# A change to a kernel

A Trainium2 kernel in raw Bass. Each change is traced through the code before it is run; then its result is given, and at the end why.

## The inputs

From the reference program:

~~~python
D_MODEL = 2048
BATCH = 1
SEQ = 256
DEPTH = 1
DEC_BATCH = 8
DEC_SEQ = 4
PAST_LEN = 2048
PAGE_SIZE = 128
N_BRANCH = 3
BRANCH_W = 3 * D_MODEL // 8
DK_A = 128
DV_A = 128
H_A = BRANCH_W // DV_A
CONV_W = 4
CHUNK_A = 64
DK_B = 64
DV_B = 128
H_B = BRANCH_W // DV_B
GLA_RANK = 16
GLA_NORMALIZER = 16.0
CHUNK_B = 16
N_C = 64
H_C = BRANCH_W // N_C
DECAY_LORA = 64
AAA_LORA = 64
GATE_LORA = 128
GN_EPS = 64e-5
D_FF = 5504
NORM_EPS = 1e-6
QKV_A = 2 * H_A * DK_A + H_A * DV_A
A_COLS = (QKV_A, H_A * DV_A, H_A, H_A)
B_COLS = (H_B * DK_B, H_B * DK_B, H_B * DV_B, H_B * DV_B, GLA_RANK)
C_COLS = (BRANCH_W, BRANCH_W, BRANCH_W, DECAY_LORA, AAA_LORA, GATE_LORA)
N_A = sum(A_COLS)
N_B = sum(B_COLS)
N_CC = sum(C_COLS)
N_GATE = N_BRANCH * D_MODEL
IN_COLS = (N_A, N_B, N_CC, N_GATE)
N_IN = sum(IN_COLS)
kernel_name = 'hybrid_gdn_gla_rwkv7_macaron_step'
~~~

The reference program's inputs, by name, type and shape:

~~~text
x_prompt: float32 [1, 256, 2048]
x_sample: float32 [8, 4, 2048]
state_gdn: float32 [1, 8, 6, 128, 128]
state_gdn_conv: float32 [1, 8, 3, 2304]
state_gla: float32 [1, 8, 6, 64, 128]
state_rwkv: float32 [1, 8, 12, 64, 64]
state_rwkv_shift: float32 [1, 8, 1, 2560]
w_in: float32 [1, 2048, 14108]
conv_a: float32 [1, 4, 2304]
a_log: float32 [1, 6]
dt_bias: float32 [1, 6]
gdn_norm: float32 [1, 128]
gla_gk_up: float32 [1, 16, 384]
gla_gk_bias: float32 [1, 384]
gla_norm: float32 [1, 128]
rwkv_mu: float32 [1, 2560]
rwkv_w0: float32 [1, 768]
rwkv_w_up: float32 [1, 64, 768]
rwkv_a0: float32 [1, 768]
rwkv_a_up: float32 [1, 64, 768]
rwkv_g_up: float32 [1, 128, 768]
rwkv_k_k: float32 [1, 768]
rwkv_k_a: float32 [1, 768]
rwkv_r_k: float32 [1, 768]
rwkv_ln_w: float32 [1, 768]
rwkv_ln_b: float32 [1, 768]
w_branch: float32 [1, 3, 768, 2048]
w_out: float32 [1, 2048, 2048]
norm_ff1: float32 [1, 2048]
w_ff1_up: float32 [1, 2048, 11008]
w_ff1_down: float32 [1, 5504, 2048]
norm_mix: float32 [1, 2048]
norm_ff2: float32 [1, 2048]
w_ff2_up: float32 [1, 2048, 11008]
w_ff2_down: float32 [1, 5504, 2048]
norm_final: float32 [2048]
~~~

## The kernel

This version passes the check below. Parts that the changes do not touch are left out, as marked.

~~~python
import math
from contextlib import ExitStack
import concourse.bass as bass
from concourse import mybir
F32 = mybir.dt.float32
F32R = mybir.dt.float32r
ALU = mybir.AluOpType
ACT = mybir.ActivationFunctionType
ADD, SUB, MUL = ALU.add, ALU.subtract, ALU.mult
P = 128
D = 2048
KD = D // P
TP, NSEQ, TS = 256, 8, 4
NT = TP + NSEQ * TS
FF = 5504
FT = FF // P
HALVES = (22, 21)
BW = 768
BT = BW // P
# ... lines 20 to 25 left out
CP, CL, CS = 32, 64, TS
BLOCKS = ((0, 128, CP), (128, 128, CP), (256, 32, CS))
GAP = 3
SEQW = TP + GAP
PW = SEQW + NSEQ * (TS + GAP)
CW = (TP // CP) * (CP + 1) + NSEQ * (CS + 1)
CWL = (TP // CL) * (CL + 1) + NSEQ * (CS + 1)
RING = 4
SLOT = 1024
AHEAD = 2
R_FF1, R_MIX, R_FF2, R_FIN, R_MU, R_W0, R_A0, R_KK, R_KA, R_RK, R_LNW, R_LNB, R_GDN, R_GLA = (
    0, 16, 32, 48, 64, 84, 90, 96, 102, 108, 114, 120, 126, 127)
R_BIAS = 72
def plan():
    ph = []
    def add(name, per_body, times, groups):
        ph.append(dict(name=name, n=per_body, times=times, groups=groups))
    def ff(f):
        for h, tiles in enumerate(HALVES):
# ... lines 45 to 49 left out
    add("low", 4, 1, 1)
    add("inC", 8, 5, 2)
    add("inA", 8, 6, 2)
# ... lines 53 to 59 stand in the diff
    for p in ph:
        p["base"] = list(use)
        p["per"] = [len(range(q, p["n"], RING)) for q in range(RING)]
        p["group0"] = group
        use = [u + p["times"] * c for u, c in zip(use, p["per"])]
        group += p["times"] * p["groups"]
# ... lines 66 to 77 stand in the diff
        base = (nc.sbuf_base + 63) // 64 * 64
        class Map:
            def __init__(self, at, end):
                self.at, self.end = (at + 31) // 32 * 32, end
            def __call__(self, name, shape, dt=F32):
                t = nc.alloc_sbuf_tensor_at(name, shape, dt, offset=self.at)
                n = 4
                for s in shape[1:]:
                    n *= s
                self.at += (n + 31) // 32 * 32
                assert self.at <= self.end, (name, self.at, self.end)
                return t
        fixed = Map(base, nc.sbuf_usable_end)
        x = fixed("x", [P, KD, NT])
        xh = fixed("xh", [P, KD, NT], F32R)
        xl = fixed("xl", [P, KD, NT], F32R)
# ... lines 94 to 115 left out
        arena0 = fixed.at
        y_at = nc.sbuf_usable_end // 64 * 64 - 3 * BT * NT * 4
# ... lines 118 to 120 left out
        stage = Map(arena0, nc.sbuf_usable_end)
        xrow = stage("xrow", [P, 3, D])
        prow = stage("prow", [P, 2, P])
# ... lines 124 to 133 stand in the diff
        work = tmp("work", [P, 2, NT])
        prodt = tmp("prodt", [P, 2, NT])
# ... lines 136 to 147 stand in the diff
            if name not in sems:
                sems[name] = ctx.enter_context(nc.semaphore(name))
            return sems[name]
        landed = [sem(f"landed{q}") for q in range(RING)]
        hi_ready = [sem(f"hi_ready{q}") for q in range(RING)]
        lo_ready = [sem(f"lo_ready{q}") for q in range(RING)]
        multiplied = [sem(f"multiplied{q}") for q in range(RING)]
        acc_empty = sem("acc_empty")
        gate_ready = sem("gate_ready")
# ... lines 157 to 161 left out
        w_branch = i["w_branch"][0].rearrange("b (k p) n -> p b k n", p=P)
# ... lines 163 to 165 left out
        def source(name, s, it):
# ... lines 167 to 176 left out
            if name.startswith("in"):
                g = 8 if name.endswith("t") else 2 * it + s // 4
                c0 = {"A": 0, "B": COL_B, "C": COL_C}[name[2]]
                return w_in[:, k:k + 4, bass.ds(g * 256 + c0, 256)], 4
            if name == "out":
# ... lines 182 to 189 stand in the diff
        def ahead(p, s, it):
            s += AHEAD
            if s < p["n"]:
                return s % RING, use(p, s, it)
# ... lines 194 to 213 left out
        def woven_units(engine, units):
            at = woven.get(engine, 0)
# ... lines 216 to 218 left out
        def next_slots(engine, upto):
            at = slots_split.get(engine, 0)
# ... lines 221 to 224 left out
        def sp_program(sp):
            for b, (t0, n, _) in enumerate(BLOCKS):
                src = i["x_prompt"][0][t0:t0 + n] if b < 2 else i["x_sample"].rearrange("b t d -> (b t) d")
                sp.dma_start(xrow[0:n, b, :], src).then_inc(sem("x_landed"), 16)
            for name in ORDER:
                p = PLAN[name]
                def body(it):
                    for s in range(p["n"]):
                        q = s % RING
                        src, kk = source(name, s, it)
                        if kk > 1 and len(src.shape) == 4:
                            dst = raw[:, q, :].rearrange("p (k c n) -> p k c n", k=kk, c=2)
# ... lines 237 to 242 left out
                        else:
                            dst = raw[:, q, 0:kk * 256].rearrange("p (k n) -> p k n", k=kk)
                            parts = [(dst[:, a:b, :], src[:, a:b, :]) for a, b in ((kk // 2, kk), (0, kk // 2))]
# ... lines 246 to 258 stand in the diff
                for b, (t0, n, _) in enumerate(BLOCKS):
                    dst = o["y_prompt"][0][t0:t0 + n] if b < 2 else o["y_sample"].rearrange("b t d -> (b t) d")
                    sp.wait_ge(sem("rows_out"), 3 * kq + b + 1)
                    sp.dma_start(dst[:, cols], xrow[0:n, b, cols]).then_inc(sem("stored"), 16)
            sp.wait_ge(sem("stored"), 12 * 16)
# ... lines 264 to 268 left out
        def pe_program(pe):
            def three(out, q, col, rh, rl, start, stop):
                w, wl = hi[:, q, col:col + P], lo[:, q, col:col + P]
                pe.matmul(out, w, rh, start=start, stop=False)
                pe.matmul(out, w, rl, start=False, stop=False)
                return pe.matmul(out, wl, rh, start=False, stop=stop)
            def phase(name):
                p = PLAN[name]
                down, br = name.startswith("down"), name == "branch"
                if not (down or name.startswith("up") and name != "up00" and name != "up10"):
                    pe.wait_ge(acc_empty, p["group0"])
                def body(it):
                    for s in range(p["n"]):
                        q = s % RING
                        pe.wait_ge(lo_ready[q], use(p, s, it) + 2)
                        if down:
                            f, h = int(name[4]), int(name[5])
                            pe.wait_ge(hid_lo, f * FT + h * HALVES[0] + s + 1)
                            for pos, pair in enumerate(down_pairs(h)):
                                if s == 0:
                                    pe.wait_ge(acc_empty, it * 4 + (p["group0"] + pos - 3))
# ... lines 290 to 296 left out
                        size = 2 if br else 4
                        g, r = s // size, s % size
                        G = it * p["groups"] + (p["group0"] + g)
                        if r == 0:
                            pe.wait_ge(acc_empty, G - 1)
                        if s < 4 and name in NORMED:
                            pe.wait_ge(sem("xn_ready"), KD * NORMED.index(name) + 4 * (s + 1))
# ... lines 304 to 316 stand in the diff
                                for c in range(2):
                                    mm = three(ps[:, g % 2 * 2 + c, 0:NT], q,
                                               (2 * k + c) * P, xh[:, 4 * r + k, :], xl[:, 4 * r + k, :],
                                               r == 0 and k == 0, r == 3 and k == 3)
                        mm.then_inc(multiplied[q], 1)
                        if late(name, it, s):
                            pe_norm(pe, NORMED.index(name))
                turns(pe, p, body)
# ... lines 325 to 332 stand in the diff
                        if n:
                            pe.wait_ge(sem("first_kept"), n)
                        else:
                            pe.wait_ge(acc_empty, G)
                    if k == 2 and r == 0:
# ... lines 338 to 347 stand in the diff
            pe_setup(pe)
# ... lines 349 to 370 left out
        def pe_setup(pe):
            for q in range(RING):
                pe.nop().then_inc(multiplied[q], 1)
# ... lines 374 to 388 left out
        def pe_norm(pe, n):
            for k in range(KD):
                pe.wait_ge(sem("sq_ready"), n * KD + k + 1)
                pe.matmul(ps[:, 7, 0:NT], ones[:, :], sq[:, k % 2, :], start=k == 0,
                          stop=k == KD - 1).then_inc(sem("sq_used"), 1)
        def act_program(act):
            def split(place):
# ... lines 396 to 398 left out
                act.activation(hi[:, q, :], raw[:, q, :], ACT.Copy).then_inc(hi_ready[q], 1)
            def phase(name):
                p = PLAN[name]
                size = {"up": 4, "do": p["n"], "br": 2}.get(name[0:2], 4)
                def body(it):
                    for s in range(p["n"]):
# ... lines 405 to 410 stand in the diff
                        G = it * p["groups"] + (p["group0"] + g)
                        if name.startswith("up"):
                            if late(name, it, s):
                                act_root(act, NORMED.index(name))
                            f, h = int(name[2]), int(name[3])
                            F = f * FT + h * HALVES[0] + (HALVES[h] - 1 if name.endswith("t") else it * 2 + g)
                            act.wait_ge(sem("gate_scaled"), F + 1)
                            act.activation(work[:, 1, :], work[:, 0, :], ACT.Silu).then_inc(gate_ready, 1)
                            act.wait_ge(sem("prod_ready"), F + 1)
# ... lines 420 to 432 stand in the diff
                for j, k in woven_units("act", units):
                    name, it, s = WOVEN_SLOTS[j]
# ... lines 435 to 443 stand in the diff
                    if c == 0:
                        act.wait_ge(sem("first_full"), n + 1)
                        if n:
                            act.wait_ge(sem("kept_stored"), 16 * n)
                        else:
                            act.wait_ge(sem("consts"), 2)
                    else:
                        act.wait_ge(multiplied[q], use(p, s, it) + 2)
                    done = acc_empty if c else sem("first_kept")
                    if name == "inA":
                        act.activation(kept[:, c, GAP:SEQW], ps[:, 6 + c, 0:TP], ACT.Copy)
                        act.activation(kept[:, c, SEQW:PW].rearrange("p (b t) -> p b t", t=GAP + TS)[:, :, GAP:],
                                       ps[:, 6 + c, TP:NT].rearrange("p (b t) -> p b t", t=TS),
                                       ACT.Copy).then_inc(done, 1)
                    else:
                        act.activation(kept[:, c, 0:NT], ps[:, 6 + c, 0:NT], ACT.Copy).then_inc(done, 1)
                    if c == 0:
                        continue
                    act.wait_ge(sem("first_kept"), n + 1)
                    if name == "inA":
# ... lines 464 to 471 stand in the diff
            def weave_split(upto):
                for j in next_slots("act", upto):
                    name, it, s = WOVEN_SLOTS[j]
                    split(ahead(PLAN[name], s, it))
# ... lines 476 to 495 left out
        def act_split(act, src, dst, n, done):
            for k in range(n):
                act.activation(dst[:, k, :], src[:, k, :], ACT.Copy).then_inc(done, 1)
        def act_setup(act):
            pass
        def act_norm(act, n):
            groups = (2, PLAN["low"]["group0"], PLAN["up10"]["group0"],
                      PLAN[LAST]["group0"] + 8)[n]
            act.wait_ge(acc_empty, groups)
            if n == 0:
                act.wait_ge(sem("x_copied"), 12)
            def high(k):
                act.wait_ge(sem("normed_ready"), n * KD + k + 1)
                act.activation(xh[:, k, :], normed[:, k % 2, :], ACT.Copy).then_inc(sem("xn_hi"), 1)
# ... lines 510 to 521 left out
        def act_square(act, n, k):
            if n or k > 1:
                act.wait_ge(sem("sq_used"), n * KD + k - 1)
# ... lines 525 to 531 left out
        def dve_program(dve):
            def split(place):
                q, u = place
                dve.wait_ge(hi_ready[q], u + 1)
                dve.tensor_tensor(lo[:, q, :], raw[:, q, :], hi[:, q, :].bitcast(F32),
                                  SUB).then_inc(lo_ready[q], 1)
            def phase(name):
                p = PLAN[name]
                size = {"up": 4, "do": p["n"], "br": 2}.get(name[0:2], 4)
                def body(it):
                    for s in range(p["n"]):
# ... lines 543 to 548 stand in the diff
                        G = it * p["groups"] + (p["group0"] + g)
                        if name.startswith("up"):
# ... lines 551 to 558 left out
                            dve.tensor_tensor(prodt[:, 0, :], ps[:, g % 2 * 2 + 1, 0:NT], rstd[:, :],
                                              MUL).then_inc(acc_empty, 1)
                            dve.wait_ge(acc_empty, G + 1)
                            dve.wait_ge(gate_ready, F + (KD // 2 * f + 1))
# ... lines 563 to 565 left out
                            dve.tensor_tensor(hidl[:, bass.ds(m, 1), :], prodt[:, 1:2, :],
                                              hidh[:, bass.ds(m, 1), :].bitcast(F32),
                                              SUB).then_inc(hid_lo, 1)
                        elif name.startswith("down"):
                            for pos, j in enumerate(down_pairs(int(name[5]))):
# ... lines 571 to 575 left out
                                dve.scalar_tensor_tensor(xx, ps[:, 2 * j:2 * j + 2, 0:NT], 0.5, xx,
                                                         MUL, ADD).then_inc(acc_empty, 1)
                        elif name == "out":
                            dve.wait_ge(multiplied[q], use(p, s, it) + 2)
                            xx = x[:, bass.ds((it * 2 + g) * 2, 2), :]
                            dve.tensor_tensor(xx, ps[:, g % 2 * 2:g % 2 * 2 + 2, 0:NT], xx,
                                              ADD).then_inc(acc_empty, 1)
                        elif name == "low":
                            dve.wait_ge(multiplied[q], use(p, s, it) + 2)
                            dve.tensor_copy(low[:, :, :], ps[:, 0:2, 0:NT]).then_inc(acc_empty, 1)
                        elif name.startswith("in"):
# ... lines 587 to 590 left out
                            for c in range(2):
                                cp = dve.tensor_copy(
                                    proj[:, bass.ds(m + c, 1), SEQW:PW].rearrange(
                                        "p o (b t) -> p (o b) t", t=GAP + TS)[:, :, GAP:],
# ... lines 595 to 621 stand in the diff
                    if k == 3:
                        weave_split(j + 1)
# ... lines 624 to 653 left out
        def dve_setup(dve):
            for q in range(RING):
                dve.nop().then_inc(lo_ready[q], 1)
            dve.wait_ge(sem("par_turned"), 1)
            dve.tensor_copy(par1[:, :], ps[:, 0, 0:P]).then_inc(acc_empty, 1)
            dve.tensor_copy(par2[:, 0:75], ps[:, 1, 0:75]).then_inc(acc_empty, 1)
# ... lines 660 to 666 left out
        def dve_norm(dve, n):
            if n in (1, 3):
                dve_root(dve, n)
            elif n:
                dve.wait_ge(acc_empty, PLAN["up10"]["group0"])
            else:
                dve.wait_ge(sem("x_copied"), 12)
            gain = (R_FF1, R_MIX, R_FF2, R_FIN)[n]
            for k in range(KD):
# ... lines 676 to 680 left out
                if k > 1:
                    dve.wait_ge(sem("xn_ready"), n * KD + k - 1)
# ... lines 683 to 692 left out
        def dve_root(dve, n):
            dve.wait_ge(sem("sq_used"), KD * (n + 1))
# ... lines 695 to 714 left out
            def need(self, step, by=1):
                self.needed[step] = self.needed.get(step, 0) + by
                self.eng.wait_ge(sem(step), self.needed[step])
# ... lines 718 to 724 left out
        proj = Map(arena0, y_c)("proj", [P, 24, PW])
        NEG = -math.exp(-0.5)
        def kind(b, long=CL):
# ... lines 728 to 791 left out
        def region(r, n, m, rows=None):
            rows = slice(0, n) if rows is None else rows
# ... lines 794 to 866 left out
        def dve_solve(dve, t, n, weave):
# ... lines 868 to 906 left out
            e.link(dve.tensor_tensor(T("tt"), region(2, n, n), T("tt"), ADD))
            e.mark(dve.tensor_copy(T("m16"), region(0, n, n)), "solve_kept")
            weave(next(units))
# ... lines 910 to 919 stand in the diff
            pool.dma_start(wloraC[0:64, :], i["rwkv_w_up"][0]).then_inc(sem("lora_landed"), 16)
# ... lines 921 to 926 left out
            pool.nop().then_inc(sem("shift_stored"), 1)
            stored = 2
            ts = tC[1]
            for g in range(2):
# ... lines 931 to 935 left out
                pool.wait_ge(sem("out_stored"), 16 * stored)
                pool.nop().then_inc(sem("C_states_stored"), 1)
# ... lines 938 to 943 left out
            for p in range(BT):
# ... lines 945 to 952 left out
                pool.wait_ge(sem("out_stored"), 16 * stored)
                pool.nop().then_inc(sem("C_so8_stored"), 1)
            e.need("C_recurred")
            pool.dma_start(gupC[:, :], i["rwkv_g_up"][0]).then_inc(sem("gup_landed"), 16)
            stored = pool_A(pool, e, stored)
            stored = pool_B(pool, e, stored)
        def pe_mixC(pe, weave):
            e = on(pe, "pe_chain")
            pe.wait_ge(acc_empty, PLAN["inA"]["group0"])
# ... lines 962 to 1128 left out
        def cums(cs, p0, b, tiles=3, long=CL):
# ... lines 1130 to 1273 left out
                        e.link(dve.tensor_tensor(A("rr"), r_, A("rr"), MUL))
# ... lines 1275 to 1294 left out
                        e.link(dve.tensor_tensor(t["qk"][0:n, 3 * par:3 * par + 3, :], parity(0, par, n, n), mb("ui"), MUL))
# ... lines 1296 to 1350 left out
                            e.mark(dve.tensor_tensor(t["vm"][:, :, :], bc(t["vT"][0:32, p, :], 1, NSEQ), sm, MUL), "ss_v_kept")
# ... lines 1352 to 1402 left out
            dve.nop().then_inc(sem("mixer_done"), 1)
# ... lines 1404 to 1442 left out
            pool.wait_ge(sem("mixer_done"), 1)
            pool.dma_start(rowsA[0:24, :], i["state_gdn_conv"][0].rearrange("b j n -> (b j) n")).then_inc(sem("a_landed"), 16)
            pool.wait_ge(sem("kept_stored"), 16 * GROUPS_A)
# ... lines 1446 to 1464 left out
        def sample_states(pool, e, stored, t, count, tag, src, dst, held=2):
            def load(h):
                pool.dma_start(t["s0", h % held][:, :, :], src(h)).then_inc(sem(f"{tag}_s0_{h % held}"), 16)
            load(0)
            load(1)
            if held > 2:
                pool.wait_ge(sem("A_decays_spent"), 1)
                load(2)
            for h in range(count):
                e.need("s_new")
                pool.dma_start(dst(h), t["s0", h % held][:, :, :]).then_inc(sem("out_stored"), 16)
                stored += 1
                pool.wait_ge(sem("out_stored"), 16 * stored)
                if h + held < count:
                    load(h + held)
            pool.nop().then_inc(sem("s_stored"), 1)
            return stored
        def pe_mixA(pe, weave):
# ... lines 1483 to 1503 left out
            for b in range(3):
                m, n, c, nch, t0, _ = kind(b)
                t = tA[b // 2]
                cols = slice(t0, t0 + n)
# ... lines 1508 to 1638 left out
        def dve_mixA(dve, weave):
# ... lines 1640 to 1682 left out
            for b in range(3):
# ... lines 1684 to 1704 left out
                e.link(dve.tensor_copy(R("gc"), ps[0:n, 1, 0:6]))
# ... lines 1706 to 1728 left out
                else:
                    e.mark(dve.tensor_tensor(pairs3(t["wr"][:, :, :], 1), chunks(q_, TS), chunks(t["eg"][:, :, :], TS), MUL), "mats")
                    dve.nop().then_inc(sem("A_decays_spent"), 1)
# ... lines 1732 to 1754 left out
                else:
# ... lines 1756 to 1765 left out
                    for h in range(6):
# ... lines 1767 to 1778 left out
                        weave(U["asso"])
            weave(U["afin"])
            dve.wait_ge(sem("s_stored"), 1)
            dve.nop().then_inc(sem("gate_free"), 1)
# ... lines 1783 to 1812 stand in the diff
            if n == P:
                t["s"] = m("sB", [P, 3, P])
                t["sw"] = m("swB", [P, 3, P])
# ... lines 1816 to 1826 stand in the diff
            for k in range(3):
                pool.dma_start(proj[:, 6 * k:6 * k + 6, 0:NT], projB[:, 6 * k:6 * k + 6, :]).then_inc(sem("projB_landed"), 16)
# ... lines 1829 to 1837 left out
            for par in range(2):
                pool.dma_start(o["gla_p"][0, 0].rearrange("(p r) k v -> r k p v", r=2)[par],
                               tB[0]["s"][64 * par:64 * par + 64, :, :]).then_inc(sem("out_stored"), 16)
            stored += 2
# ... lines 1842 to 1849 stand in the diff
            pe.wait_ge(sem("mixer_done"), 2)
            for p in range(3):
# ... lines 1852 to 1912 left out
            weave(U["bfin"])
            pe_head_norm(e, pe, "B", sqB)
            weave(U["bfin"])
# ... lines 1916 to 1924 stand in the diff
                t = tB[b // 2]
# ... lines 1926 to 1937 left out
                if n == P:
                    for j in range(nch):
                        e.need("sc_os")
                        for par in range(2):
                            ins = act.activation(ybuf[:, YB + par:YB + 6:2, t0 + CP * j:t0 + CP * j + CP],
                                                 ps[:, par, 0:3 * CP].rearrange("p (h t) -> p h t", t=CP), ACT.Copy)
                        e.mark(ins, "sc_o_kept")
                        weave(U["bsco"])
                else:
# ... lines 1947 to 1969 stand in the diff
            e.link(dve.memset(padB[:, :], 0.0))
            e.need("b_consts", 3)
# ... lines 1972 to 1979 left out
            for b in range(3):
                m, n, c, nch, t0, _ = kind(b, CP)
                t = tB[b // 2]
                if b == 2:
                    dve.nop().then_inc(sem("state_whole"), 1)
# ... lines 1985 to 1988 left out
                C = lambda k: chunks(t[k][:, :, :], c)
# ... lines 1990 to 1995 stand in the diff
                if n == P:
                    e.link(dve.scalar_tensor_tensor(A("rr"), q_, 64 ** -0.5, A("rr"), MUL, MUL))
# ... lines 1998 to 2008 left out
                    ins = dve.tensor_tensor(t["qk"][0:n, 3 * par:3 * par + 3, :], parity(0, par, n, n),
                                            bc((upper32 if n == P else m["ui"])[:, :], 1, 3), MUL)
# ... lines 2011 to 2023 left out
                else:
                    for p in range(3):
                        for par in range(2):
                            ins = dve.tensor_tensor(t["vm"][:, par, :, :], bc(t["vT"][0:32, 2 * p + par, :], 1, NSEQ), bc(seqmask[:, :], 2, P), MUL)
# ... lines 2028 to 2039 left out
                        for par in range(2):
                            yy = ybuf[:, YB + 2 * p + par, t0:t0 + n]
                            ins = dve.tensor_tensor(yy, ps[:, 2 + par, 0:32], yy, ADD)
                            if par:
                                e.mark(ins, "ss_s_kept")
# ... lines 2045 to 2061 stand in the diff
                   ("rwkv_a0", R_A0, 6), ("rwkv_k_k", R_KK, 6), ("rwkv_k_a", R_KA, 6),
                   ("rwkv_r_k", R_RK, 6), ("rwkv_ln_w", R_LNW, 6), ("rwkv_ln_b", R_LNB, 6),
                   ("gdn_norm", R_GDN, 1), ("gla_norm", R_GLA, 1)]
        PROWS = len(vectors) + 2
        def pool_program(pool):
# ... lines 2067 to 2086 left out
            pool.nop().then_inc(sem("consts"), 1)
# ... lines 2088 to 2111 left out
            pool.nop().then_inc(sem("consts"), 1)
# ... lines 2113 to 2155 left out
~~~

## The check

Each version is built for the chip and then run in the instruction-level simulator with its race detector on. The run must end, and the outputs must be finite and agree with the reference within bounds. A version can fail by a data race, a semaphore race, a deadlock, NaN or inf, wrong values, a read of memory that it has not written, or a refusal by the build. The simulator fills memory that was never written with NaN and refuses most reads of bytes that still belong to an earlier tile. The race detector takes semaphore waits and drains, with what follows from them, as order. Queue order serves between TensorE's matmuls and transposes, except in the row-tile case below; on another engine it does not order a compute instruction's write after an earlier compute instruction's read, whatever the distance. It also counts as data races, when nothing orders them, two engines on one PSUM bank and 32-partition quadrant, reads included; two matmuls from different row tiles of one tiling mode into one bank and quadrant; and two Pool instructions in which different Q7 cores both read or both write the same 16 partitions, the cores being counted from each operand's start partition. A wait on an engine's compute instruction covers its earlier compute instructions. Most reads of SBUF or PSUM bytes last written under another tensor's name are refused, padding included.

## Change 1, to the kernel above

~~~diff
--- before.py
+++ after.py
@@ -53,7 +53,9 @@
     add("inB", 8, 4, 2)
     add("inBt", 4, 1, 1)
     add("gate", 8, 12, 2)
-    add("branch", 12, 4, 6)
+    add("brC", 8, 2, 4)
+    add("brA", 8, 2, 4)
+    add("branch", 8, 2, 4)
     add("out", 8, 4, 2)
     ff(1)
     use, group = [0] * RING, 2
@@ -66,12 +68,15 @@
     return {p["name"]: p for p in ph}
 PLAN = plan()
 ORDER = list(PLAN)
-WOVEN = ("inA", "inB", "inBt", "gate")
+WOVEN = ("inA", "inB", "inBt", "gate", "brC", "brA")
 WOVEN_SLOTS = [(name, it, s) for name in WOVEN for it in range(PLAN[name]["times"])
                for s in range(PLAN[name]["n"])]
 GROUPS_A = PLAN["inB"]["group0"] - PLAN["inA"]["group0"]
 GROUPS_B = PLAN["gate"]["group0"] - PLAN["inB"]["group0"]
-GROUPS_G = PLAN["branch"]["group0"] - PLAN["gate"]["group0"]
+GROUPS_G = PLAN["brC"]["group0"] - PLAN["gate"]["group0"]
+GROUPS_R = PLAN["branch"]["group0"] - PLAN["brC"]["group0"]
+def slots_of(name):
+    return 2 if name.startswith("br") else 4
 def build(nc, i, o):
     ctx = ExitStack()
     with ctx:
@@ -124,10 +129,14 @@
         ymap = Map(y_at, nc.sbuf_usable_end)
         ybuf = ymap("ybuf", [P, 3 * BT, NT])
         YB, YA, YC = 0, BT, 2 * BT
-        BRANCHES, Y_OF = (0, 2, 1), (YA, YC, YB)
+        BRANCH_OF, Y_OF = {"brC": 2, "brA": 0, "branch": 1}, {"brC": YC, "brA": YA, "branch": YB}
+        Y_ORDER = [Y_OF[name] + k for name in ("brC", "brA", "branch") for k in range(BT)]
         ysp = Map(y_at - 2 * 3 * BT * NT * 4, y_at)
-        yh = ysp("yh", [P, 3 * BT, NT], F32R)
-        yl = ysp("yl", [P, 3 * BT, NT], F32R)
+        ysplit = ysp("ysplit", [P, 2 * 3 * BT, NT], F32R)
+        def y_high(y):
+            return ysplit[:, y if y < BT else y + BT, :]
+        def y_low(y):
+            return ysplit[:, y + BT if y < BT else y + 3 * BT, :]
         mmap = Map(y_at, nc.sbuf_usable_end)
         merged = mmap("merged", [P, KD, NT])
         tmp = Map(hid.at, y_at)
@@ -136,12 +145,14 @@
         sq = tmp("sq", [P, 2, NT])
         rstd = tmp("rstd", [P, NT])
         normed = tmp("normed", [P, 2, NT])
-        bmap = Map(arena0, ysp.at)
-        gates = bmap("gates", [P, 2, 3, 2 * NT])
+        gates = Map(arena0, arena0 + 12 * PW * 4)("gates", [P, 2, 3, 2 * NT])
+        bmap = Map(arena0 + 18 * PW * 4, y_at - 2 * 3 * BT * NT * 4)
+        raws = bmap("raws", [P, 2, 2, 2 * NT])
         gated = bmap("gatedY", [P, 2, NT])
         projA = nc.dram_tensor("projA", (P, 24, PW), F32, kind="Internal").ap()
         projB = nc.dram_tensor("projB", (P, 18, NT), F32, kind="Internal").ap()
         gatesD = nc.dram_tensor("gatesD", (P, 3, KD * NT), F32, kind="Internal").ap()
+        rawsD = nc.dram_tensor("rawsD", (P, 2, KD * NT), F32, kind="Internal").ap()
         ps = ctx.enter_context(nc.psum_tensor("ps", [P, 8, 512], F32))
         sems = {}
         def sem(name):
@@ -182,8 +193,8 @@
                 return w_out[:, k:k + 4, bass.ds((2 * it + s // 4) * 256, 256)], 4
             if name == "gate":
                 return w_in[:, k:k + 4, bass.ds((2 * it + s // 4) * 256 + COL_GATE, 256)], 4
-            pair, n, r = s // 6, BRANCHES[s // 2 % 3], s % 2
-            return w_branch[:, n, 3 * r:3 * r + 3, bass.ds((2 * it + pair) * 256, 256)], 3
+            n, r = BRANCH_OF[name], s % 2
+            return w_branch[:, n, 3 * r:3 * r + 3, bass.ds((4 * it + s // 2) * 256, 256)], 3
         def use(p, s, it):
             q = s % RING
             return it * p["per"][q] + (p["base"][q] + s // RING)
@@ -246,13 +257,6 @@
                         sp.wait_ge(lo_ready[q], use(p, s, it) + 1)
                         for dst, src in parts:
                             sp.dma_start(dst, src).then_inc(landed[q], 16)
-                        if name == "branch" and s % 6 == 3:
-                            pair = s // 6
-                            sp.wait_ge(sem("B_whole"), 1)
-                            sp.wait_ge(sem("kept_stored"), 16 * (GROUPS_A + GROUPS_B + GROUPS_G))
-                            sp.wait_ge(acc_empty, it * 6 + (p["group0"] + 3 * pair - 3))
-                            sp.dma_start(gates[:, pair, :, :],
-                                         gatesD[:, :, bass.ds(it * (4 * NT) + 2 * pair * NT, 2 * NT)]).then_inc(sem("gates_landed"), 16)
                 turns(sp, p, body)
             for kq in range(4):
                 cols = slice(kq * 512, (kq + 1) * 512)
@@ -304,13 +308,13 @@
                         if name == "out" and s < 4:
                             pe.wait_ge(sem("merged_ready"), 2 * s + 2)
                         if br:
-                            y0 = Y_OF[g % 3] + 3 * r
-                            if s < 6:
-                                pe.wait_ge(sem("y_ready"), 3 * (s + 1))
+                            y0 = YB + 3 * r
+                            if s < 2:
+                                pe.wait_ge(sem("y_ready"), 2 * BT + 3 * (s + 1))
                             for k in range(3):
                                 for c in range(2):
                                     mm = three(ps[:, g % 2 * 2 + c, 0:NT], q, (2 * k + c) * P,
-                                               yh[:, y0 + k, :], yl[:, y0 + k, :],
+                                               y_high(y0 + k), y_low(y0 + k),
                                                r == 0 and k == 0, r == 1 and k == 2)
                         else:
                             for k in range(4):
@@ -325,8 +329,9 @@
             def weave(units):
                 for j, k in woven_units("pe", units):
                     name, it, s = WOVEN_SLOTS[j]
-                    p, q, r = PLAN[name], s % RING, s % 4
-                    G = p["group0"] + it * p["groups"] + s // 4
+                    size = slots_of(name)
+                    p, q, r = PLAN[name], s % RING, s % size
+                    G = p["group0"] + it * p["groups"] + s // size
                     n = G - PLAN["inA"]["group0"]
                     c, half = divmod(k, 2)
                     if k == 0 and r == 0:
@@ -338,10 +343,18 @@
                         pe.wait_ge(acc_empty, G)
                     if k == 0:
                         pe.wait_ge(lo_ready[q], use(p, s, it) + 2)
-                    for kk in (2 * half, 2 * half + 1):
-                        mm = three(ps[:, 6 + c, 0:NT], q, (2 * kk + c) * P, xh[:, 4 * r + kk, :],
-                                   xl[:, 4 * r + kk, :], r == 0 and kk == 0, r == 3 and kk == 3)
-                    if k == 1 and r == 3:
+                    if size == 2:
+                        y0 = Y_OF[name] + 3 * r
+                        if it == 0 and s < 2 and k == 0:
+                            pe.wait_ge(sem("y_ready"), Y_ORDER.index(y0) + 3)
+                        for kk in (2,) if half else (0, 1):
+                            mm = three(ps[:, 6 + c, 0:NT], q, (2 * kk + c) * P, y_high(y0 + kk),
+                                       y_low(y0 + kk), r == 0 and kk == 0, r == 1 and kk == 2)
+                    else:
+                        for kk in (2 * half, 2 * half + 1):
+                            mm = three(ps[:, 6 + c, 0:NT], q, (2 * kk + c) * P, xh[:, 4 * r + kk, :],
+                                       xl[:, 4 * r + kk, :], r == 0 and kk == 0, r == 3 and kk == 3)
+                    if k == 1 and r == size - 1:
                         mm.then_inc(sem("first_full"), 1)
                     if k == 3:
                         mm.then_inc(multiplied[q], 1)
@@ -405,6 +418,10 @@
                         q = s % RING
                         if not (name == LAST and it == 1 and s + AHEAD >= p["n"]):
                             split(ahead(p, s, it))
+                        if name == "branch" and s % 2 == 0:
+                            act.wait_ge(sem("gates_landed"), it * 64 + 16 * (s // 2 + 1))
+                            gg = gates[:, s // 2 % 2, :, :]
+                            act.activation(gg, gg, ACT.Sigmoid).then_inc(gate_ready, 1)
                         if (s + 1) % size:
                             continue
                         g = s // size
@@ -420,13 +437,9 @@
                             m = HALVES[int(name[3])] - 1 if name.endswith("t") else it * 2 + g
                             act.activation(hidh[:, bass.ds(m, 1), :], prodt[:, 1:2, :],
                                            ACT.Copy).then_inc(hid_hi, 1)
-                        if name == "branch" and g % 3 == 0:
-                            act.wait_ge(sem("gates_landed"), it * 32 + 16 * (g // 3 + 1))
-                            gg = gates[:, g // 3, :, :]
-                            act.activation(gg, gg, ACT.Sigmoid).then_inc(gate_ready, 1)
-                        if name == "branch" and g % 3 == 2:
-                            act.wait_ge(sem("gated"), it * 4 + 2 * (g // 3 + 1))
-                            pair = bass.ds((it * 2 + g // 3) * 2, 2)
+                        if name == "branch":
+                            act.wait_ge(sem("gated"), it * 4 + (g + 1))
+                            pair = bass.ds((it * 4 + g) * 2, 2)
                             act.activation(xh[:, pair, :], merged[:, pair, :], ACT.Copy).then_inc(sem("merged_hi"), 1)
                 turns(act, p, body, name == LAST)
             def weave(units):
@@ -435,9 +448,10 @@
                     p, q = PLAN[name], s % RING
                     if k == 0:
                         weave_split(j + 1)
-                    if k % 2 == 0 or s % 4 < 3:
+                    size = slots_of(name)
+                    if k % 2 == 0 or s % size < size - 1:
                         continue
-                    g = it * p["groups"] + s // 4
+                    g = it * p["groups"] + s // size
                     G = p["group0"] + g
                     n = G - PLAN["inA"]["group0"]
                     c = k // 2
@@ -464,8 +478,12 @@
                         dst, src = projA[:, 2 * g:2 * g + 2, :], kept[:, :, :]
                     else:
                         m = n - GROUPS_A
-                        dst = (projB[:, 2 * m:2 * m + 2, :] if name != "gate" else
-                               gatesD[:, g // 8, g % 8 * 2 * NT:(g % 8 * 2 + 2) * NT].rearrange("p (c t) -> p c t", c=2))
+                        if name == "gate":
+                            dst = gatesD[:, g // 8, g % 8 * 2 * NT:(g % 8 * 2 + 2) * NT].rearrange("p (c t) -> p c t", c=2)
+                        elif size == 2:
+                            dst = rawsD[:, BRANCH_OF[name] // 2, g * 2 * NT:(g * 2 + 2) * NT].rearrange("p (c t) -> p c t", c=2)
+                        else:
+                            dst = projB[:, 2 * m:2 * m + 2, :]
                         src = kept[:, :, 0:NT]
                     act.wait_ge(acc_empty, G + 1)
                     act.dma_start(dst, src).then_inc(sem("kept_stored"), 16)
@@ -543,6 +561,15 @@
                         q = s % RING
                         if not (name == LAST and it == 1 and s + AHEAD >= p["n"]):
                             split(ahead(p, s, it))
+                        if name == "branch" and s % 2 == 0:
+                            g = s // 2
+                            dve.wait_ge(gate_ready, it * 4 + (FT + g + 1))
+                            dve.wait_ge(sem("raws_landed"), it * 64 + 16 * (g + 1))
+                            rr = raws[:, g % 2, :, :]
+                            dve.tensor_tensor(rr, rr, gates[:, g % 2, 0:3:2, :], MUL).then_inc(sem("raws_gated"), 1)
+                            dve.wait_ge(sem("raws_gated"), it * 4 + (g + 1))
+                            dve.tensor_tensor(merged[:, bass.ds((it * 4 + g) * 2, 2), :].rearrange("p c t -> p (c t)"),
+                                              rr[:, 0, :], rr[:, 1, :], ADD).then_inc(sem("raws_summed"), 1)
                         if (s + 1) % size:
                             continue
                         g = s // size
@@ -595,27 +622,20 @@
                                     ps[:, b + c, TP:NT].rearrange("p (b t) -> p b t", t=TS))
                             cp.then_inc(acc_empty, 1)
                         elif name == "branch":
-                            n, m = g % 3, (it * 2 + g // 3) * 2
                             dve.wait_ge(multiplied[q], use(p, s, it) + 2)
-                            if n == 0:
-                                dve.wait_ge(gate_ready, it * 2 + (FT + g // 3 + 1))
-                            br = ps[:, g % 2 * 2:g % 2 * 2 + 2, 0:NT]
-                            gg = gates[:, g // 3, BRANCHES[n], :].rearrange("p (c t) -> p c t", c=2)
-                            if n == 0:
-                                dve.tensor_tensor(merged[:, bass.ds(m, 2), :], gg, br,
-                                                  MUL).then_inc(acc_empty, 1)
-                            else:
-                                dve.tensor_tensor(gated[:, :, :], gg, br,
-                                                  MUL).then_inc(acc_empty, 1)
-                                dve.wait_ge(acc_empty, G + 1)
-                                mm = merged[:, bass.ds(m, 2), :]
-                                dve.tensor_tensor(mm, mm, gated[:, :, :], ADD).then_inc(sem("gated"), 1)
-                                dve.wait_ge(sem("gated"), it * 4 + (2 * (g // 3) + n))
-                            if n == 2:
-                                dve.wait_ge(sem("merged_hi"), it * 2 + (g // 3 + 1))
-                                pair = bass.ds(m, 2)
-                                dve.tensor_tensor(xl[:, pair, :], merged[:, pair, :], xh[:, pair, :].bitcast(F32),
-                                                  SUB).then_inc(sem("merged_ready"), 1)
+                            m = (it * 4 + g) * 2
+                            gg = gates[:, g % 2, BRANCH_OF[name], :].rearrange("p (c t) -> p c t", c=2)
+                            dve.tensor_tensor(gated[:, :, :], gg, ps[:, g % 2 * 2:g % 2 * 2 + 2, 0:NT],
+                                              MUL).then_inc(acc_empty, 1)
+                            dve.wait_ge(acc_empty, G + 1)
+                            dve.wait_ge(sem("raws_summed"), it * 4 + (g + 1))
+                            mm = merged[:, bass.ds(m, 2), :]
+                            dve.tensor_tensor(mm, mm, gated[:, :, :], ADD).then_inc(sem("gated"), 1)
+                            dve.wait_ge(sem("gated"), it * 4 + (g + 1))
+                            dve.wait_ge(sem("merged_hi"), it * 4 + (g + 1))
+                            pair = bass.ds(m, 2)
+                            dve.tensor_tensor(xl[:, pair, :], merged[:, pair, :], xh[:, pair, :].bitcast(F32),
+                                              SUB).then_inc(sem("merged_ready"), 1)
                 turns(dve, p, body, name == LAST)
             def weave(units):
                 for j, k in woven_units("dve", units):
@@ -910,10 +930,10 @@
             e.need("solve_out")
             e.mark(dve.tensor_tensor(T("tt"), region(2, n, n), T("tt"), ADD), "solve_kept")
             weave(next(units))
-        U = dict(feat=6, hist=16, shift=60, rec=6, bfeat=6, lora=6, lora2=3, kk=8, prod=9, tok=2,
+        U = dict(feat=6, hist=16, shift=40, rec=6, bfeat=9, lora=6, lora2=3, kk=8, prod=9, tok=2,
                  wz=2, z=1, scz=1, sco=2, s0t=2, ssz=1, szt=2, sso=3, s8t=2, fin=4,
-                 conv=4, head=8, hl=8, aba=4, gc=6, aprod=8, az=4, ascz=2, asco=6, assz=1, asso=2,
-                 bgk=20, fin2=15, hn=12, afin=8, afin2=15, bfin=10, bprod=3, bsco=1, bsso=4)
+                 conv=3, head=8, hl=8, aba=4, gc=6, aprod=8, az=4, ascz=2, asco=6, assz=1, asso=2,
+                 bgk=22, fin2=15, hn=12, afin=8, afin2=15, bfin=16, bprod=4, bsco=2, bsso=5)
         def pool_mixers(pool):
             e = on(pool, "pool_chain2")
             pool.wait_ge(acc_empty, PLAN["inC"]["group0"])
@@ -1783,30 +1803,35 @@
             dve_head_norm(e, dve, "A", sqG, zgG[:, :, :], YA, R_GDN)
             weave(U["afin2"])
             dve.nop().then_inc(sem("mixer_done"), 1)
-        def dve_head_norm(e, dve, tag, sq_, gate, y0, gain, meanwhile=None):
+        def dve_head_norm(e, dve, tag, sq_, gate, y0, gain):
             Y = ybuf[:, y0:y0 + 6, :]
             e.mark(dve.tensor_tensor(sq_[:, :, :], Y, Y, MUL), "hn_sq")
-            if meanwhile:
-                meanwhile(0, 2 * BT)
             e.need("fin_rs")
             e.link(dve.scalar_tensor_tensor(Y, Y, par1[:, gain:gain + 1], sq_[:, :, :], MUL, MUL))
             e.link(dve.tensor_tensor(Y, Y, gate, MUL))
         startB = arena0 + 18 * PW * 4
-        mapB = Map(startB, y_at)
+        ys_at = y_at - 2 * 2 * BT * NT * 4
+        mapB = Map(startB, ys_at)
         upper32 = mapB("upper32", [P, P])
         notlead = mapB("notlead", [P, CW])
+        csB_at = mapB.at
         csB = mapB("csB", [P, 3, CW])
+        sqB = Map(startB, ys_at)("sqB", [P, BT, NT])
         startB = mapB.at
-        preB = Map(startB, y_at)
+        preB = Map(startB, ys_at)
         gkupB = Map(y_at - 2048, y_at)("gkupB", [RANK, 384])
         gxB = preB("gxB", [P, 3, NT])
         glB = preB("glB", [P, 3, NT])
         padB = preB("padB", [P, CW])
         def maps_B(n, tag):
-            m = Map(startB, y_at)
-            t = {"qk": m("qk" + tag, [P, 6, n])}
+            m = Map(startB, ys_at)
+            t = {}
             for k in ("dm", "ri", "ki", "kl", "rr"):
                 t[k] = m(k + tag, [P, 3, n])
+            if n < P:
+                m = Map(csB_at, ys_at)
+                t["vm"] = m("vmB", [32, 2, NSEQ, P])
+            t["qk"] = m("qk" + tag, [P, 6, n])
             t["klT"] = m("klT" + tag, [P, 3, P])
             t["vT"] = m("vT" + tag, [P, 6, P])
             t["pl"] = m("pl" + tag, [P, 3, 8])
@@ -1816,11 +1841,9 @@
             else:
                 for k in range(2):
                     t["s0", k] = m(f"s0B{k}", [P, NSEQ, P])
-                t["vm"] = m("vmB", [32, 2, NSEQ, P])
                 t["rr2"] = m("rr2B", [P, 3, 2 * 32])
             return t
         tB = [maps_B(P, "Bp"), maps_B(32, "Bs")]
-        sqB = Map(startB, y_at)("sqB", [P, BT, NT])
         def pool_B(pool, e, stored):
             pool.wait_ge(sem("mixer_done"), 2)
             pool.wait_ge(sem("kept_stored"), 16 * (GROUPS_A + GROUPS_B))
@@ -1842,8 +1865,20 @@
             pool.wait_ge(sem("out_stored"), 16 * stored)
             pool.nop().then_inc(sem("state_stored"), 2)
             rows = lambda x, p: x[0].rearrange("b h k v -> (h k) b v")[p * P:(p + 1) * P]
-            return sample_states(pool, e, stored, tB[1], 3, "B",
-                                 lambda p: rows(i["state_gla"], p), lambda p: rows(o["gla_s"], p))
+            stored = sample_states(pool, e, stored, tB[1], 3, "B",
+                                   lambda p: rows(i["state_gla"], p), lambda p: rows(o["gla_s"], p))
+            pool.wait_ge(sem("gates_free"), 1)
+            pool.wait_ge(sem("kept_stored"), 16 * (GROUPS_A + GROUPS_B + GROUPS_G))
+            for pair in range(KD // 2):
+                if pair > 1:
+                    pool.wait_ge(sem("merged_ready"), pair - 1)
+                cols = slice(2 * pair * NT, 2 * (pair + 1) * NT)
+                pool.dma_start(gates[:, pair % 2, :, :], gatesD[:, :, cols]).then_inc(sem("gates_landed"), 16)
+                if pair == 0:
+                    pool.wait_ge(sem("B_whole"), 1)
+                    pool.wait_ge(sem("kept_stored"), 16 * (GROUPS_A + GROUPS_B + GROUPS_G + GROUPS_R))
+                pool.dma_start(raws[:, pair % 2, :, :], rawsD[:, :, cols]).then_inc(sem("raws_landed"), 16)
+            return stored
         def pe_mixB(pe, weave):
             e = on(pe, "pe_chain")
             pe.wait_ge(sem("gk_landed"), 16)
@@ -1916,9 +1951,12 @@
             e.need("sums_read", 6)
         def act_mixB(act, weave):
             e = on(act, "act_chain")
+            act.wait_ge(sem("mixer_done"), 2)
+            split_y(act, 0, BT)
             e.need("B_gx")
             e.link(act.activation(glB[:, :, :], glB[:, :, :], ACT.Exp, scale=-1.0))
             e.mark(act.activation(glB[:, :, :], glB[:, :, :], ACT.Ln, bias=ones[:, 0:1]), "B_gl")
+            split_y(act, BT, 2 * BT)
             weave(U["bgk"])
             for b in range(3):
                 m, n, c, nch, t0, _ = kind(b, CP)
@@ -1947,23 +1985,26 @@
                     for p in range(3):
                         weave(U["bsso"])
             weave(U["bfin"])
-            e.need("gate_free")
             e.link(act.activation(proj[:, 12:18, 0:NT], proj[:, 12:18, 0:NT], ACT.Silu))
-            split_y(act, Y_ORDER[0:2 * BT])
             act_root_of(e, act, sqB, 1.0 / P, 0, 1)
             weave(U["bfin"])
             act.wait_ge(sem("B_whole"), 1)
-            split_y(act, Y_ORDER[2 * BT:])
-        Y_ORDER = [y + k for y in Y_OF for k in range(BT)]
-        def split_y(act, tiles):
-            for k in tiles:
-                act.activation(yh[:, k, :], ybuf[:, k, :], ACT.Copy).then_inc(sem("y_hi"), 1)
+            split_y(act, 2 * BT, 3 * BT)
+        def split_y(act, k0, k1):
+            for y in Y_ORDER[k0:k1]:
+                act.activation(y_high(y), ybuf[:, y, :], ACT.Copy).then_inc(sem("y_hi"), 1)
+        def rest_y(dve, k0, k1):
+            for k in range(k0, k1):
+                y = Y_ORDER[k]
+                dve.wait_ge(sem("y_hi"), k + 1)
+                dve.tensor_tensor(y_low(y), ybuf[:, y, :], y_high(y).bitcast(F32), SUB).then_inc(sem("y_ready"), 1)
         def dve_mixB(dve, weave):
             e = on(dve, "dve_chain")
             e.need("B_gk")
             for p in range(3):
                 e.link(dve.tensor_scalar(gxB[:, p, :], ps[:, p, 0:NT], par2[:, R_BIAS + p:R_BIAS + p + 1], None, ADD))
             e.mark(dve.scalar_tensor_tensor(glB[:, :, :], gxB[:, :, :], -1.0, gxB[:, :, :], MUL, ALU.max), "B_gx")
+            rest_y(dve, 0, BT)
             weave(U["bgk"])
             e.need("B_gl")
             e.link(dve.scalar_tensor_tensor(gxB[:, :, :], gxB[:, :, :], 0.0, glB[:, :, :], ALU.min, SUB))
@@ -1990,6 +2031,8 @@
                 A = lambda k: t[k][:, :, :]
                 e.link(dve.tensor_tensor(C("dm"), inc, mid, SUB))
                 e.mark(dve.tensor_tensor(C("kl"), end, inc, SUB), "diff")
+                if b == 0:
+                    rest_y(dve, BT, 2 * BT)
                 e.need("B_exps")
                 q_, k_ = proj[:, 0:3, t0:t0 + n], proj[:, 3:6, t0:t0 + n]
                 e.link(dve.scalar_tensor_tensor(A("ri"), q_, 64 ** -0.5, A("ri"), MUL, MUL))
@@ -2045,17 +2088,12 @@
                             else:
                                 e.link(ins)
             weave(U["bfin"])
+            dve.nop().then_inc(sem("gates_free"), 1)
+            dve_head_norm(e, dve, "B", sqB, proj[:, 12:18, 0:NT], YB, R_GLA)
+            weave(U["bfin"])
             dve.wait_ge(sem("s_stored"), 2)
-            dve.nop().then_inc(sem("gate_free"), 1)
-            def rest(k0, k1):
-                for k in range(k0, k1):
-                    y = Y_ORDER[k]
-                    dve.wait_ge(sem("y_hi"), k + 1)
-                    dve.tensor_tensor(yl[:, y, :], ybuf[:, y, :], yh[:, y, :].bitcast(F32), SUB).then_inc(sem("y_ready"), 1)
-            dve_head_norm(e, dve, "B", sqB, proj[:, 12:18, 0:NT], YB, R_GLA, rest)
-            weave(U["bfin"])
             dve.nop().then_inc(sem("B_whole"), 1)
-            rest(2 * BT, 3 * BT)
+            rest_y(dve, 2 * BT, 3 * BT)
             dve.wait_ge(sem("y_ready"), 3 * BT)
         vectors = [("norm_ff1", R_FF1, 16), ("norm_mix", R_MIX, 16), ("norm_ff2", R_FF2, 16),
                    ("norm_final", R_FIN, 16), ("rwkv_mu", R_MU, 20), ("rwkv_w0", R_W0, 6),
~~~

### Trace

1. Hunks in order.
- `plan`: `branch` 12x4x6 becomes `brC`, `brA`, `branch`, each 8x2x4. `WOVEN` gains `brC`, `brA`; `GROUPS_R` and `slots_of` are new.
- Buffers: `yh`/`yl` become `ysplit`. `gates` moves to `arena0`; `raws` and `gated` go at `arena0 + 18 * PW * 4`. `rawsD` is a new DRAM tensor.
- `source`: branch index and columns. SP: the `gates` loads are removed.
- PE: the `branch` operands, and the weave with size 2 on banks 6 and 7.
- ACT: a sigmoid at every even branch slot, `merged_hi` per group, and weave stores into `rawsD`.
- DVE: `raws_gated`, `raws_summed`, then `gated` and `merged_ready` per group.
- `U` counts. `dve_head_norm` loses `meanwhile`. B maps end at `ys_at`; `sqB` and `vmB` move.
- `pool_B`: loads `gates` and `raws` on `gates_landed` and `raws_landed`.
- ACT and DVE in mixer B: `split_y` and `rest_y` are earlier, `gates_free` is new, `gate_free` is gone there.

2. Do the counts still meet? Slots: 48 before, 3 x 16 = 48 now. Groups: 24 before, 8 + 8 + 8 = 24 now. Per ring slot the old body gave 3 x 4 = 12 uses; the new ones give 2 x 2 x 3 = 12. The bases of `out` and later phases are unchanged. `gate_ready` in the branch gives 8 increments; the second feed-forward waits with `KD // 2 * f + 1`, so 8 is what it expects. This closes.

3. Source indices. `4 * it + s // 2` runs 0..7, times 256 columns gives 2048. The weave writes `rawsD[:, BRANCH_OF[name] // 2, g * 2 * NT:...]`: brC at row 1, brA at row 0. DVE multiplies by `gates[:, g % 2, 0:3:2, :]`, rows 0 and 2, which are A and C. The rows match.

4. Woven matmuls with size 2. For k = 0..3, c, half are (0,0), (0,1), (1,0), (1,1). Half 0 takes kk 0, 1 and half 1 takes kk 2; start is at r 0, kk 0, stop at r 1, kk 2. `first_full` comes at k 1, r 1, after chunk 0 is whole. ACT skips until `s % size` is 1 and k is odd. This is consistent.

5. `ysplit` has 36 tiles of 1152 bytes. B: high 0..5, low 6..11. Others (y 6..17): high 12..23, low 24..35. No overlap. Tiles 12..35 start at `y_at - 24 * 1152`, which is `ys_at`, and the B maps now end there. `gkupB` sits at `y_at - 2048`, under tiles 34 and 35, the low parts of y 16 and 17. DVE writes these in `rest_y(dve, 0, BT)` after `e.need("B_gk")`, which follows the PE products that use `gkupB`. ACT's high parts of y 12..17 go to tiles 18..23. Closed as far as printed.

6. PE waits for `Y_ORDER.index(y0) + 3`: brC gives 3 and 6, brA 9 and 12. DVE raises the first six before `bgk` and the next in block 0. Could a weave reach these slots before mixer A ends, and hang? 212 slots make 848 units, against 720; the calls that spend the units are largely left out, so the sum cannot be formed here.

7. Does `gates` fit over `proj`? PW = 259 + 56 = 315; twelve rows are 15120 bytes, `gates` takes 2 x 3 x 576 x 4 = 13824. Rows 12 to 17, the B gate, are clear of it. Pool waits for `gates_free`, posted by DVE after its three blocks.

8. `sqB` takes 6912 bytes from the start of B. `upper32` 512, `notlead` 1216 and `csB` 3648 give 5376, so `sqB` reaches 1536 bytes into the block tiles, all spent by the head norm. `vmB` starts at offset 1728, length 8192, and ends at 9920; under it lie `csB` and the sample block's `dm` to `rr`. `qk` of that block starts after it. Whether `rr` is read by then is in the left-out lines. `raws` (9216 bytes) is loaded after `B_whole`, which follows the `sqB` readers.

9. `merged` shares bytes with `ybuf`. Its first write in `branch` follows `dve.wait_ge(sem("y_ready"), 3 * BT)`, and each `y_ready` follows a `y_hi` from ACT, so both engines have read `ybuf`. Closed.

10. Pool loop, by hand. Pair 0: `gates` DMA raises `gates_landed` by 16; then waits for `B_whole` and for all stores; then `raws` DMA raises `raws_landed` by 16. Pair 1: the guard `if pair > 1` is false, so `gates` slot 1 and `raws` slot 1 are issued at once, on the same two semaphores. Nothing in between waits for `raws_landed` or `gates_landed`; `B_whole` is a DVE `nop` not tied to either load.

11. Readers of pair 0: ACT `act.wait_ge(sem("gates_landed"), it * 64 + 16 * (s // 2 + 1))`, value 16; DVE waits for `raws_landed` at 16. Are the increments that give 16 surely those of pair 0? Two DMAs are in flight on one semaphore. The Trainium skill's page on DMA says that in such a case a wait can pass before the earlier one has landed, because the later one's engine completions fill the count; it also says that DMAs on one queue are not ordered in completion. For `raws` the two issues are separated only by the issue of `gates` for pair 1, with no wait.

12. Does the pattern go on? Pair 2 waits for `merged_ready` 1, so pair 0 is spent, but pair 1 may still be in flight. The pair 1 readers want 32, and the increments of pair 2 can fill it. A middle trip: pair 5 waits for `merged_ready` 4, which closes pair 3 while pair 4 is open. The last, pair 7, waits for 6, with pair 6 open. Each reader but the last has a possible later neighbour in flight.

13. Is this new? The removed SP block waited for `acc_empty, it * 6 + (p["group0"] + 3 * pair - 3)`; for pair 1 that needs the first branch group drained, and DVE drains it only after `gate_ready`, itself after `gates_landed` 16. So only one load was open at a time. `sample_states` gives each held slot its own semaphore, `{tag}_s0_{h % held}`. The new loop has neither guard.

14. Remaining: `out` waits for `merged_ready` 2s + 2, covering tiles 4s..4s+3. Slot reuse of `raws` and `gates` is held by `merged_ready` pair - 1, whose instruction comes after both reads. `gated` is rewritten only after the `gated` wait. All close.

15. Weighing. The certain finding is the pair of shared landing semaphores with two loads open: the waits at 16, 32 and on can be met by different increments. The same gap could be seen as a data race on `raws` or `gates`, yet the wait itself is ambiguous first. Unit totals and `vmB` over `rr` stay open but show no fault in print. The forecast is a semaphore race on `gates_landed` or `raws_landed`.

Verdict before the run: it fails with a semaphore race (chance of passing: 15 in 100).

### Result

The version failed with a semaphore race.

~~~text
SemaphoreRace: Pool (I-3127) increments semaphore 159:gates_landed from 16 to 32 and is not ordered after Activation (I-5503)'s wait for it >= 16, which can be met by Pool (I-3123) (incremented it to 16) and also by this update: on hardware the wait may pass after either.
~~~

## Trying a fix

Steps 10 to 13 already found this fault. Pool I-3123 and I-3127 are the `gates` loads of pairs 0 and 1; Activation I-5503 is the sigmoid's wait for 16. `raws_landed` has the same slip. Each half of both double buffers needs its own landing semaphore.

~~~diff
--- before.py
+++ after.py
@@ -420,5 +420,5 @@
                             split(ahead(p, s, it))
                         if name == "branch" and s % 2 == 0:
-                            act.wait_ge(sem("gates_landed"), it * 64 + 16 * (s // 2 + 1))
+                            act.wait_ge(sem(f"gates_landed{s // 2 % 2}"), it * 32 + 16 * (s // 4 + 1))
                             gg = gates[:, s // 2 % 2, :, :]
                             act.activation(gg, gg, ACT.Sigmoid).then_inc(gate_ready, 1)
@@ -565,5 +565,5 @@
                             g = s // 2
                             dve.wait_ge(gate_ready, it * 4 + (FT + g + 1))
-                            dve.wait_ge(sem("raws_landed"), it * 64 + 16 * (g + 1))
+                            dve.wait_ge(sem(f"raws_landed{g % 2}"), it * 32 + 16 * (g // 2 + 1))
                             rr = raws[:, g % 2, :, :]
                             dve.tensor_tensor(rr, rr, gates[:, g % 2, 0:3:2, :], MUL).then_inc(sem("raws_gated"), 1)
@@ -1874,9 +1874,9 @@
                     pool.wait_ge(sem("merged_ready"), pair - 1)
                 cols = slice(2 * pair * NT, 2 * (pair + 1) * NT)
-                pool.dma_start(gates[:, pair % 2, :, :], gatesD[:, :, cols]).then_inc(sem("gates_landed"), 16)
+                pool.dma_start(gates[:, pair % 2, :, :], gatesD[:, :, cols]).then_inc(sem(f"gates_landed{pair % 2}"), 16)
                 if pair == 0:
                     pool.wait_ge(sem("B_whole"), 1)
                     pool.wait_ge(sem("kept_stored"), 16 * (GROUPS_A + GROUPS_B + GROUPS_G + GROUPS_R))
-                pool.dma_start(raws[:, pair % 2, :, :], rawsD[:, :, cols]).then_inc(sem("raws_landed"), 16)
+                pool.dma_start(raws[:, pair % 2, :, :], rawsD[:, :, cols]).then_inc(sem(f"raws_landed{pair % 2}"), 16)
             return stored
         def pe_mixB(pe, weave):
~~~

Each semaphore now gets four loads, counted to 64. Pair p + 2 is issued only after `merged_ready` p + 1, which DVE posts after both readers of pair p have waited, so no later increment can meet an earlier wait. Two iterations of two loads per slot give `it * 32`. Two more semaphores are needed. The risk left is a second fault, such as the weave totals or `vmB` over `rr`, that this one hid. Chance of passing: 77 in 100.

The patched version passed the check.

The run confirms that a landing semaphore per half lets the version through; it was not run on a chip. It cures the fault: no wait can now be met by a later load. Both loads stay in flight and nothing of the change is given up; the price is two more semaphores. The `raws_landed` half was neither reported nor tested alone, so the run does not prove it. The printed lines show no further place to mend.

## Why change 1 failed

For DMA loads that share a semaphore, a wait for at least a count is safe only if every increment that it did not count is ordered after the wait, or after the increments that it counted. The next pair's load was ordered after neither. The Trainium skill's DMA page gives the reason: a load's engines finish independently, so a later load can fill the count while bytes of the earlier one are missing.

Before the change, SP's wait on `lo_ready` for the weight ring kept the two `gates` loads apart.

By that page a chip could be harmed too, with the sigmoid taken over stale gates (not run).

The trace in hindsight. The forecast before the run was right. Steps 10 and 11 decided it.

Step 1 says that `gates` moves to `arena0`; it stays there, since the old `bmap` began at `arena0` with `gates` as its first tile. Nothing else rests on that.

Step 13 has a false reason: "for pair 1 that needs the first branch group drained". At it 0 and pair 1 the wait is `acc_empty` at `group0`, and draining group G gives G + 1, so only the group before `branch` is needed. The old loads were kept apart by `sp.wait_ge(lo_ready[q], use(p, s, it) + 1)`: at s 9 it needs the split of slot 5, which DVE issues at s 3, after its `gate_ready` wait at s 1.

The patched version's pass closes the doubts of steps 6 and 8 for the simulator; both rested on left-out lines.

To carry over. When DMA loads that share a semaphore are moved to another queue or run further ahead, check for each wait on it that every load the wait does not count is ordered after that wait, or after the increments that it counts. Where neither holds, give loads that may be in flight together semaphores of their own, or restore that order with a wait. Look for the order that the old place gave through other waits, here the weight ring's `lo_ready`.
